# A change to a kernel

A Trainium2 kernel in Tile. Each change is traced through the code before it is run; then its result is given, and at the end why.

## The inputs

From the reference program:

~~~python
D_MODEL = 1024
BATCH = 1
SEQ = 1024
DEPTH = 1
CHUNK = 64
Q_BLOCK = 128
MEM_LEN = 256
EPS = 1e-6
MLA_HEADS = 4
MLA_Q_RANK = 256
MLA_KV_RANK = 128
MLA_NOPE = 64
MLA_ROPE = 32
MLA_V = 128
ROPE_THETA = 10000.0
FOX_HEADS = 4
FOX_DIM = 64
CHK_HEADS = 4
CHK_DIM = 64
CHK_LEFT = 8
BAND = (CHK_LEFT + 1) * CHUNK
REL_MAX = 128
REL_SIZE = (CHUNK - 1) + REL_MAX + 1
A_WIDTH = MLA_HEADS * MLA_V
B_WIDTH = FOX_HEADS * FOX_DIM
C_WIDTH = CHK_HEADS * CHK_DIM
MIX_WIDTH = A_WIDTH + B_WIDTH + C_WIDTH
IN_SIZES = (MLA_Q_RANK, MLA_KV_RANK, MLA_ROPE,
            B_WIDTH, B_WIDTH, B_WIDTH, FOX_HEADS,
            C_WIDTH, C_WIDTH, C_WIDTH)
IN_WIDTH = sum(IN_SIZES)
IN_SPLIT_POINTS = tuple(int(v) for v in np.cumsum(IN_SIZES)[:-1])
CROSS_HEADS = 4
CROSS_DIM = 128
CROSS_WIDTH = CROSS_HEADS * CROSS_DIM
FFN_HIDDEN = ((-(-(8 * D_MODEL) // 3) + 255) // 256) * 256
DEPTH_2 = 2
N_A = DEPTH_2 // 2
N_B = DEPTH_2 - N_A
EXPAND = 2
A_WIDTH_2 = EXPAND * D_MODEL
def setup_inputs(seed=0):
    out = dict(first_inputs(seed))
    for name, value in second_inputs(seed + 1).items():
        if name != "x":
            out[name + "_2"] = value
    return out
def setup_inputs(seed=0):
    import zlib
    import numpy as np
    out = dict(_drawn_inputs(seed))
    spreads = {}
    factors = {'norm_cross': 8.0,
     'norm_mem': 8.0,
     'norm_g_2': 4.283,
     'ada_b_2': 3.867,
     'a_scale_2': 3.146,
     'kv_norm_g_2': 8.0,
     'kv_ada_b_2': 8.0,
     'b_sinks_2': 50.548,
     'rel_bias_2': 3.385}
    for name, (base, spread) in spreads.items():
        noise = np.random.default_rng([zlib.crc32(name.encode()), seed]).standard_normal(out[name].shape)
        drawn = base * np.exp(spread * noise) if base else spread * noise
        out[name] = jnp.asarray(drawn.astype(out[name].dtype))
    for name, factor in factors.items():
        out[name] = (out[name] * factor).astype(out[name].dtype)
    return out
~~~

## The kernel

This version passes the check below. Parts that the changes do not touch are left out, as marked.

~~~python
from contextlib import ExitStack, contextmanager, nullcontext
import concourse.bass as bass
import concourse.tile as tile
from concourse import mybir
from concourse._compat import with_exitstack
F32 = mybir.dt.float32
F32R = mybir.dt.float32r
BF16 = mybir.dt.bfloat16
AF = mybir.ActivationFunctionType
ALU = mybir.AluOpType
AX = mybir.AxisListType
PSUM = bass.MemoryType.PSUM
DRAM = bass.MemoryType.DRAM
S = 1024
HW = 512
# ... lines 16 to 29 left out
def run(*gens):
    for g in gens:
        for _ in g:
            pass
def chain(*gens):
    for g in gens:
        yield from g
def weave(main, fill=None, rate=0.0, bg=(), every=1, lower=nullcontext):
    credit, n = 0.0, 0
    bg = list(bg)
    for t in main:
        yield t
        credit = min(credit + t * rate, 4.0)
        while fill is not None and credit > 0:
            with lower():
                u = next(fill, DONE)
            if u is DONE:
                fill = None
                break
            if u is None:
                break
            credit -= u
            yield u
        n += 1
        if n % every == 0:
            for g in list(bg):
                try:
                    next(g)
                except StopIteration:
                    bg.remove(g)
    for g in bg:
        run(g)
# ... lines 62 to 67 left out
def mix(main, bg, every=1):
    for n, t in enumerate(main, 1):
        yield t
        if n % every == 0:
            next(bg, None)
@with_exitstack
def tile_net(ctx: ExitStack, tc: tile.TileContext, I: dict, out: bass.AP, dbg=None):
    nc = tc.nc
    V, A, G, T = nc.vector, nc.scalar, nc.gpsimd, nc.tensor
    def dump(name, ap):
        if dbg is not None and name in dbg:
            nc.sync.dma_start(out=dbg[name], in_=ap)
    cst = ctx.enter_context(tc.tile_pool(name="cst", bufs=1))
    tmpp = ctx.enter_context(tc.tile_pool(name="tmpp", bufs=3))
    smp = ctx.enter_context(tc.tile_pool(name="smp", bufs=23))
    wp = ctx.enter_context(tc.tile_pool(name="wp", bufs=3))
# ... lines 84 to 88 left out
    lane, tmps = [None], [0]
    @contextmanager
    def on(name, priority=0):
        old, lane[0] = lane[0], name
        with tc.high_priority(priority) if priority else nullcontext():
            yield
        lane[0] = old
    def tmp(name="tmp"):
        tmps[0] += 1
        second = tmps[0] % 5 in (1, 3) if lane[0] is None else lane[0] == "fill"
        return tmpp.tile([128, 528], F32, tag="tmp2" if second else "tmp", name=name, bufs=2 if second else 3)
# ... lines 100 to 102 left out
    def wide(name="wd"):
# ... lines 104 to 123 left out
    def load_w(upto):
        while wpos[0] < min(upto, len(wlist)):
            key, src, n, _ = wlist[wpos[0]]
            raw = wp.tile([128, 1024], F32, tag="wraw", name="wraw", bufs=2)
# ... lines 128 to 131 left out
    def split_w(upto):
        while wpos[1] < min(upto, len(wlist)):
            load_w(wpos[1] + 2)
            key, src, n, own = wlist[wpos[1]]
            raw = wraw.pop(key)
            if own is not None:
                wh, wl = wown[own](), wown[own]()
            else:
                wh = wp.tile([128, 1024], F32R, tag="wh", name="wh")
# ... lines 141 to 199 left out
    plan("kv_k", I["w_kv_k"])
    plan("kv_v", I["w_kv_v"])
    for t in range(8):
        plan(("q", t), I["b_w_in"][t])
        plan(("bz", t), I["b_w_in"][8 + t])
# ... lines 205 to 210 left out
        for f in range(NPART):
            plan(("bo", f, e), I["b_w_out"][f, :, 768:1024], 256)
    def split(h, l, src):
        A.activation(out=h, in_=src, func=AF.Copy)
# ... lines 215 to 222 stand in the diff
    ident = cst.tile([128, 128], F32, name="ident")
    nc.sync.dma_start(out=ident, in_=I["k_ident"])
    vec = cst.tile([128, NVEC], F32, name="vec")
    nc.sync.dma_start(out=vec, in_=I["vec"])
    ones = cst.tile([128, 128], F32, name="ones")
    V.memset(ones, 1.0)
# ... lines 229 to 231 left out
    V.tensor_copy(out=identb, in_=ident)
    ada = cst.tile([128, 64], F32, name="ada")
# ... lines 234 to 236 left out
    class Norm:
        def __init__(self, n, width=HW, eng=None, scale=None):
            self.n, self.width, self.eng, self.acc = n, width, eng or V, None
            self.scale = scale
        def add(self, a, i=0):
            kw = {} if self.scale is None else {"scale": self.scale(i)}
            if self.acc is None:
                self.acc = tmpp.tile([128, HW], F32, tag="acc", name="acc", bufs=3)[:, :self.width]
                A.activation(out=self.acc, in_=a, func=AF.Square, **kw)
                return
            sq = tmp("sq")[:, :self.width]
            A.activation(out=sq, in_=a, func=AF.Square, **kw)
            self.eng.tensor_tensor(out=self.acc, in0=self.acc, in1=sq, op=ALU.add)
        def total(self):
# ... lines 251 to 257 stand in the diff
        def per_token(self, cols, rows):
            r = rsqrt(self.total(), self.n)
            V.tensor_copy(out=cols, in_=r)
            spread(r, rows)
# ... lines 262 to 265 left out
        V.tensor_scalar(out=v, in0=ss, scalar1=1.0 / n, scalar2=eps, op0=ALU.mult, op1=ALU.add)
        return v
    def power(v):
        r = small(v.shape[-1], "nr")
        G.tensor_tensor(out=r, in0=v, in1=half[:, :v.shape[-1]], op=ALU.pow)
        return r
    def spread(r, o=None):
# ... lines 273 to 280 stand in the diff
        return o
    def apply_norm(a, r, gain, h, l, shift=None, eng=None):
        xn = tmp("xn")[:, :r.shape[-1]]
        (eng or V).tensor_tensor(out=xn, in0=a, in1=r, op=ALU.mult)
        if shift is None:
            A.activation(out=h, in_=xn, func=AF.Copy, scale=gain)
            V.scalar_tensor_tensor(out=l, in0=xn, scalar=gain, in1=h.bitcast(F32), op0=ALU.mult, op1=ALU.subtract)
        else:
            A.activation(out=xn, in_=xn, func=AF.Identity, scale=gain, bias=shift)
            split(h, l, xn)
    def g_apply(aps, r, gains, X, shifts=None, k0=0):
        for i, a in enumerate(aps):
            apply_norm(a, r, gains(i), X[0][:, k0 + i, :], X[1][:, k0 + i, :], None if shifts is None else shifts(i))
            yield 0.0
    def order(nf, tail=2):
# ... lines 296 to 298 left out
        t = list(range(max(nf - tail, 0), nf))
        return o + [(f, 0) for f in t] + [(f, 1) for f in t]
    def g_dense(wsel, seq, kt, X, evac, ps_of=None, k0=0, first=None):
        first = first or (lambda f: wsel(f)[0])
        for f, hf in seq:
            key, off = wsel(f)
            wh, wl = getw(key)
            ps = (ps_of or wide)()
            Xh, Xl = X[hf]
            for k in range(kt):
                sl = slice(off + k * 128, off + (k + 1) * 128)
                mm3(ps, wh[:, sl], wl[:, sl], Xh[:, k0 + k, :], Xl[:, k0 + k, :], k == 0, k == kt - 1)
                if k == kt - 1:
                    evac(f, hf, ps)
                if k == min(1, kt - 1):
                    ahead(first(f))
                yield 0.65
# ... lines 316 to 333 left out
    keep = keepst.enter_context(tc.tile_pool(name="keep", bufs=1))
# ... lines 335 to 344 left out
    xp = xist.enter_context(tc.tile_pool(name="xin", bufs=1))
    X = [(xp.tile([128, 8, HW], F32R, name=f"xih{hf}"), xp.tile([128, 8, HW], F32R, name=f"xil{hf}"))
# ... lines 347 to 350 left out
    def g_raw(src, n, gain, h, l, nm, cols, rows):
        w = HW // n
        for q in range(8 // n):
            t = ring.tile([128, n, w], F32, tag="ring", name="ring", bufs=RING)
            nc.sync.dma_start(out=t, in_=src(q))
            for e in range(n):
                k = q * n + e
                A.activation(out=h[:, k, :], in_=t[:, e, :], func=AF.Copy, scale=vc(gain, k))
                V.scalar_tensor_tensor(out=l[:, k, :], in0=t[:, e, :], scalar=vc(gain, k), in1=h[:, k, :].bitcast(F32),
# ... lines 360 to 365 stand in the diff
        yield from g_raw(lambda q: I["xT"][:, q:q + 1, hs(hf)], 1, "norm_mix", *X[hf], Norm(1024, eng=G),
                         rxt[:, 4 * hf:4 * hf + 4], rx[:, hs(hf)])
        V.tensor_tensor(out=rope[0:64, hs(hf)], in0=rope[0:64, hs(hf)], in1=rx[0:64, hs(hf)], op=ALU.mult)
        yield 0.0
    def evac_in(f, hf, ps):
        if f == 0:
            V.tensor_tensor(out=kpe[64:96, hs(hf)], in0=ps[0:32], in1=rope[0:32, hs(hf)], op=ALU.mult)
            t = tmp("rt")
            V.tensor_tensor(out=t[64:96, :HW], in0=ps[32:64], in1=rope[32:64, hs(hf)], op=ALU.mult)
            V.tensor_tensor(out=kpe[64:96, hs(hf)], in0=kpe[64:96, hs(hf)], in1=t[64:96, :HW], op=ALU.add)
            V.tensor_tensor(out=lf[64:68, hs(hf)], in0=ps[64:68], in1=rx[64:68, hs(hf)], op=ALU.mult)
            A.activation(out=lf[64:68, hs(hf)], in_=lf[64:68, hs(hf)], func=AF.Identity, bias=vc("f_bias")[64:68])
        elif f <= 3:
            V.tensor_tensor(out=cq[:, f - 1, hs(hf)], in0=ps, in1=rx[:, hs(hf)], op=ALU.mult)
        else:
            t = tmp("qkev")
            V.scalar_tensor_tensor(out=t[:, :HW], in0=ps, scalar=0.125 if f in (4, 5, 8, 9) else 1.0, in1=rx[:, hs(hf)],
                                   op0=ALU.mult, op1=ALU.mult)
            nc.sync.dma_start(out=d_qk[f - 4, :, hs(hf)], in_=t[:, :HW])
    def g_latent_norm():
        for hf in range(2):
            nm = Norm(256)
# ... lines 388 to 393 stand in the diff
                               (cqh[:, :, hs(hf)], cql[:, :, hs(hf)]))
            nm = Norm(128)
            nm.add(cq[:, 2, hs(hf)])
            yield 0.0
            r = nm.rstd()
# ... lines 399 to 401 left out
    def g_setup(pool):
# ... lines 403 to 410 left out
        V.tensor_copy(out=on33, in_=z33)
        V.tensor_copy(out=on33[0:1], in_=ones[0:1])
        V.tensor_copy(out=on33[32:33], in_=ones[0:1])
        yield 0.0
        ta = ya[:, 3, :]
        one4 = ones[64:68, 0:1]
        A.activation(out=ta[64:68], in_=lf[64:68], func=AF.Abs)
        yield 0.0
        V.tensor_copy(out=maskb, in_=mk)
        A.activation(out=ta[64:68], in_=ta[64:68], func=AF.Exp, scale=-1.0)
# ... lines 421 to 424 left out
        A.activation(out=ta[64:68], in_=ta[64:68], func=AF.Ln, bias=one4)
        bv = pool.tile([4, 384], F32, name="bv")
        V.tensor_copy(out=bv, in_=psb[:4, :384])
        V.tensor_scalar(out=bv, in0=bv, scalar1=psb[:4, 0:1], scalar2=None, op0=ALU.subtract)
        nc.sync.dma_start(out=d_bc, in_=bv.rearrange("h (o t) -> h o t", o=1).to_broadcast([4, 128, 384]))
        yield 0.0
        V.scalar_tensor_tensor(out=ta[64:68], in0=lf[64:68], scalar=0.0, in1=ta[64:68], op0=ALU.min, op1=ALU.subtract)
        V.tensor_scalar(out=ta[64:68], in0=ta[64:68], scalar1=-1.0, scalar2=None, op0=ALU.mult)
# ... lines 433 to 435 left out
        V.tensor_tensor_scan(out=lf[64:68], data0=one4.to_broadcast([4, S]), data1=ta[64:68], initial=0.0, op0=ALU.mult, op1=ALU.add)
# ... lines 437 to 442 left out
    def g_in_v(b):
        w = [getw(("in_v", b, 0)), getw(("in_v", b, 1))]
        for st in range(8):
            Xh, Xl = X[st // 4]
            tk = slice((st % 4) * 128, (st % 4) * 128 + 128)
            ps = wide()[:, :256]
            for k in range(8):
                wh, wl = w[k // 4]
# ... lines 451 to 464 left out
    with tc.tile_pool(name="ring", bufs=1) as ring:
# ... lines 466 to 481 left out
        run(weave(g_dense(inw, [(3, 0), (3, 1)], 8, X, evac_in), bg=[gm], every=2))
    seq = [(f, hf) for f in range(4, 12) for hf in range(2)]
    with tc.tile_pool(name="aset", bufs=1) as aset:
# ... lines 485 to 491 left out
        for i, (ps, o, bias) in enumerate(segs):
# ... lines 493 to 504 left out
        for i, (ps, o, _) in enumerate(segs):
# ... lines 506 to 511 left out
        V.reciprocal(out=sm[:, 0:1], in_=sm[:, 0:1])
# ... lines 513 to 585 left out
    def heads_attend(pool, heads, scale_of, scores, items_of, out_of, prep, late, live_max=4):
        tiles, bg = {}, [None, None]
# ... lines 588 to 592 left out
        def exps(row, st):
            segs, K, j0, nm = st
# ... lines 595 to 624 left out
        A.activation(out=t[a, :w], in_=ps[b, :w], func=AF.Copy)
        V.tensor_tensor(out=dst, in0=ps[a, :w], in1=t[a, :w], op=ALU.add)
    yb, yc = ya[:, 0:2, :], ya[:, 2:4, :]
    with tc.tile_pool(name="at", bufs=1, side="right") as at:
# ... lines 629 to 679 left out
        def mla_scores(h, b):
            (qh, ql), (kh, kl) = mq[h], mk_[h]
            K = 128 * (b + 1)
            qs = slice(b * 128, b * 128 + 128)
            segs, t = [], 0.0
            for o in range(0, K, 512):
# ... lines 686 to 689 left out
                last = o + w == K
# ... lines 691 to 715 left out
        def g_ckv():
            for f in range(8):
                wh, wl = getw(("ckv", f))
                ps = mmtile()[:, :256]
                for st in range(1 if f < 4 else 2):
                    for k in range(8):
                        sl = slice(k * 128, (k + 1) * 128)
                        if f < 4:
                            mm3(ps, wh[:, sl], wl[:, sl], mh[:, k, :], ml[:, k, :], k == 0, k == 7)
                        else:
                            tk = slice(st * 128, st * 128 + 128)
                            mm3(ps[:, tk], mh[:, k, tk], ml[:, k, tk], wh[:, sl], wl[:, sl], k == 0, k == 7)
                t = tmp("ckev")
# ... lines 729 to 731 left out
                else:
                    for st in range(2):
                        tk = slice(st * 128, st * 128 + 128)
                        A.activation(out=t[:, tk], in_=ps[:, tk], func=AF.Copy, scale=rmt[:, st:st + 1])
                    nc.sync.dma_start(out=d_cv[:, f - 4, :], in_=t[:, :256])
                yield 2.6
        def ysplit():
            return [[keep8("Y" + e, F32R).rearrange("p (a b) -> p a b", a=4) for e in "hl"] for hf in range(2)]
        def g_ynorm(src, nk, k0, Y):
            for hf in range(2):
                nm = Norm(nk * 128)
# ... lines 743 to 748 stand in the diff
        def g_wo(key, nf, kt, seq, src, dst, Y):
            t = {}
            def load(i):
                if i < len(seq):
                    f, hf = seq[i]
                    t[seq[i]] = tmpp.tile([128, HW], F32, tag="acc", name="xt", bufs=3)
# ... lines 755 to 761 left out
            yield from g_dense(lambda f: ((key, f // nf), (f % nf) * kt * 128), seq, kt, Y, evac, mmtile)
        fhf = [(f, hf) for f in range(8) for hf in range(2)]
        ops64 = {}
        def prep64(h):
# ... lines 766 to 770 left out
            vr = tmp("vr")[:, :HW].rearrange("p (t d) -> p t d", t=8)
# ... lines 772 to 796 left out
        def scores64(ps, h, qs, ks, more=()):
# ... lines 798 to 803 left out
        def fox_scores(h, b):
            K = 128 * (b + 1)
# ... lines 806 to 837 left out
        def chk_scores(h, b):
            j0 = max(0, b - 4)
            K = 128 * (b + 1 - j0)
# ... lines 841 to 871 left out
        def g_fill():
# ... lines 873 to 877 left out
            Y = ysplit()
            with tc.high_priority(-LOWER):
                run(g_ynorm(ya, 4, 0, Y))
            yield 0.2
            yield from g_wo("o_a", 2, 4, fhf, I["xT"], d_y1, Y)
            while ndone[0] < 32:
                yield None
            Y = ysplit()
            with tc.high_priority(-LOWER):
                run(g_ynorm(yb, 2, 4, Y))
            yield 0.2
            yield from g_wo("o_b", 4, 2, fhf, d_y1, d_x, Y)
# ... lines 890 to 892 left out
        lane[0] = "main"
        run(weave(heads_attend(at, range(12), lambda h: sc96 if h < 4 else 1.0,
                               lambda h, b: SCORES[h // 4](h, b), items_of, out_of, prep, start64, 5), fill, 0.5, lower=lambda: on("fill", LOWER)))
        lane[0] = None
        Y = ysplit()
        gy = g_ynorm(yc, 2, 6, Y)
        run(weave(fill, bg=[gy], every=2))
        run(gy)
    yast.close()
# ... lines 902 to 915 stand in the diff
        def __init__(self, norm=True, gate=None, eng=None, raw=None):
            self.nm = [Norm(1024, eng=eng), Norm(1024, eng=eng)] if norm else None
            self.gate, self.raw = gate, raw
        def __call__(self, f, hf, ps):
            if self.gate is None:
                V.tensor_tensor(out=xt(f, hf), in0=xt(f, hf), in1=ps, op=ALU.add)
            else:
                V.scalar_tensor_tensor(out=xt(f, hf), in0=ps, scalar=self.gate(f), in1=xt(f, hf),
                                       op0=ALU.mult, op1=ALU.add)
            if self.nm is not None:
                self.nm[hf].add(xt(f, hf), f)
            if self.raw is not None:
                self.raw(f, hf)
    def raw_split(f, hf, gains, X):
        A.activation(out=X[hf][0][:, f, :], in_=xt(f, hf), func=AF.Copy, scale=gains(f))
        V.scalar_tensor_tensor(out=X[hf][1][:, f, :], in0=xt(f, hf), scalar=gains(f),
# ... lines 932 to 936 left out
    def g_norm(nm, hf, gains, X, shifts=None):
        r = nm.rstd()
        yield 0.0
        yield from g_apply([xt(k, hf) for k in range(8)], r, gains, X, shifts)
    seqA, seqB = [(f, 0) for f in range(8)], [(f, 1) for f in range(8)]
    owc = lambda f: (("o_c", f // 4), (f % 4) * 256)
    X = [Xtile(), Xtile()]
    gn = lambda i: vc("norm_cross", i)
# ... lines 945 to 952 stand in the diff
    with tc.tile_pool(name="cr", bufs=1) as cr:
        q = [(cr.tile([128, 4, HW], F32R, name=f"cqh{hf}"), cr.tile([128, 4, HW], F32R, name=f"cql{hf}"))
             for hf in range(2)]
        sc128 = 128.0 ** -0.5
        def evac_q(f, hf, ps):
            t = tmp("qn")[:, :HW]
            V.tensor_tensor(out=t, in0=ps, in1=rq[hf], op=ALU.mult)
            split(q[hf][0][:, f, :], q[hf][1][:, f, :], t)
        cks, cvs = {}, {}
        def load_ck(h):
            t = tmp("ldk")[:, :256]
            nc.sync.dma_start(out=t, in_=d_ck[:, h, :])
            return t
        def load_cv(h):
            t = tmp("ldv")[:, :256].rearrange("p (a b) -> p a b", a=2)
            nc.sync.dma_start(out=t, in_=d_cv[:, h, :].rearrange("p (a b) -> p a b", a=2))
            return t
        def split_ck(h, t):
            cks[h] = [cr.tile([128, 256], F32R, tag=f"ck{e}", name="ck", bufs=2) for e in range(2)]
            split(*cks[h], t)
        def split_cv(h, t):
            cvs[h] = [cr.tile([128, 2, 128], F32R, tag=f"cv{e}", name="cv", bufs=2) for e in range(2)]
            split(*cvs[h], t)
        def g_cross_half(hf, Xo):
# ... lines 977 to 994 left out
            def exps(row, st):
# ... lines 996 to 1000 left out
                for e in range(2):
                    A.activation(out=pt[:, 2 * b2 + e, :], in_=ps[:, e * 256:e * 256 + 256], func=AF.Exp,
                                 bias=mx[:, e:e + 1], scale=sc128, accum_out=sm[:, e:e + 1])
# ... lines 1004 to 1019 left out
            def head(row, before):
# ... lines 1021 to 1025 left out
                elif (h, 1) not in ld and b2 == 1:
# ... lines 1027 to 1029 left out
                    if ck is not None:
# ... lines 1031 to 1034 left out
        run(g_dense(cqw, [(0, 0), (1, 0), (0, 1), (1, 1)], 8, X, evac_q, first=lambda f: ("cq", 0)))
        split_ck(0, load_ck(0))
        run(g_dense(cqw, [(2, 0), (2, 1), (3, 0)], 8, X, evac_q))
        Xo = [Xtile(), None]
        rest = g_dense(cqw, [(3, 1)], 8, X, evac_q, mmtile)
        ga = weave(g_cross_half(0, Xo[0]), rest, 1.0)
        run(ga)
        run(rest)
        Xo[1] = Xtile()
        cow = [lambda f, e=e: (("co", f // 2, e), (f % 2) * 512) for e in range(2)]
        res = Residual()
        coA = g_dense(cow[0], seqA, 4, Xo, res, mmtile)
        run(weave(g_cross_half(1, Xo[1]), coA, 0.75))
# ... lines 1048 to 1056 stand in the diff
        cact = ff.tile([128, 8], F32, name="cact", bufs=1)
        A.activation(out=cact, in_=vc("c_2", 0, 8), func=AF.Silu)
        def g_modulation(ch):
            acc = ff.tile([128, 1024], F32, tag="wide", name="aacc", bufs=6)
            raws = {}
            def load(k):
                if k < 8:
                    raws[k] = ff.tile([128, 1024], F32, tag="wide", name="araw", bufs=6)
                    nc.sync.dma_start(out=raws[k], in_=I["ada_w"][ch, k])
            load(0)
            load(1)
            yield 0.0
# ... lines 1069 to 1075 stand in the diff
                load(k + 2)
                yield 0.0
            for h in range(2):
                tp = tptile("adt")
                for j in range(4):
                    T.transpose(tp[:, j * 128:(j + 1) * 128], acc[:, (4 * h + j) * 128:(4 * h + j + 1) * 128], ident)
                yield 0.4
                V.tensor_reduce(out=ada[:, ch * 8 + h * 4:ch * 8 + h * 4 + 4],
                                in_=tp.rearrange("p (a b) -> p a b", a=4), op=ALU.add, axis=AX.X)
                yield 0.0
        def g_gu(c, H):
            for jj in range(2):
                j = 2 * c + jj
                sg = {}
                def evac_g(f, hf, ps):
                    sg[hf] = tmp("sg")[:, :HW]
# ... lines 1092 to 1094 left out
                def evac_u(f, hf, ps):
# ... lines 1096 to 1098 left out
                    split(H[0][:, jj, hf, :], H[1][:, jj, hf, :], sg[hf])
                for part in ((((0, 0),), ((0, 1),)) if c == 0 else (((0, 0), (0, 1)),)):
                    yield from g_dense(lambda f: (("gate", j), 0), part, 8, X, evac_g, wide, first=lambda f: ("gate", j))
                    yield from g_dense(lambda f: (("up", j), 0), part, 8, X, evac_u, wide,
                                       first=lambda f: ("gate" if c == 0 else "up", j))
# ... lines 1104 to 1119 left out
        mods = chain(*[g_modulation(ch) for ch in range(8)])
        Hs = []
        for c in range(NCH):
            Hs.append(Htile())
            if c == 0:
# ... lines 1125 to 1127 left out
                for hf in range(2):
                    gr = g_apply([xt(k, hf) for k in range(8)], rf[hf], gf, X[hf])
                    run(weave(take(gu, 16), bg=[gr], every=2))
                run(gu)
            else:
                run(mix(g_gu(c, Hs[c]), mods, 5))
            if 1 <= c < NCH - 1:
                run(mix(g_down(c - 1, seqA + seqB, add), mods, 3))
        run(mods)
        V.tensor_tensor(out=ada[:, 0:48], in0=ada[:, 0:48], in1=vc("ada_b_2", 0, 48), op=ALU.add)
        V.tensor_tensor(out=ada[:, 48:64], in0=ada[:, 48:64], in1=vc("kv_ada_b_2", 0, 16), op=ALU.add)
        for (so, gname, gi) in ((8, "norm_g_2", 0), (32, "norm_g_2", 8), (56, "kv_norm_g_2", 0)):
            V.scalar_tensor_tensor(out=ada[:, so:so + 8], in0=ada[:, so:so + 8], scalar=1.0, in1=vc(gname, gi, 8),
                                   op0=ALU.add, op1=ALU.mult)
        sums = [(Norm(1024), Norm(1024, eng=G, scale=lambda i: vc("final_norm", i))) for _ in range(2)]
        gg = smp.tile([128, 8], F32, tag="gg", name="gg", bufs=1)
        V.tensor_tensor(out=gg, in0=vc("final_norm", 0, 8), in1=ada[:, 8:16], op=ALU.mult)
        def add_sums(f, hf, ps):
            add(f, hf, ps)
# ... lines 1147 to 1152 stand in the diff
            x5.append(power(v[0]))
            yield 0.0
            yield from g_apply([xt(k, hf) for k in range(8)], r2, lambda i: gg[:, i:i + 1], Xo,
                               lambda i: ada[:, i:i + 1])
        def g_x5(hf, x5):
            r1 = spread(x5[hf])
            yield 0.0
            for k in range(8):
                V.scalar_tensor_tensor(out=xt(k, hf), in0=xt(k, hf), scalar=vc("final_norm", k), in1=r1,
# ... lines 1162 to 1164 left out
        X, x5 = [Xtile(), None], []
        run(weave(g_down(9, seqB, add_sums, 2), bg=[g_two_norms(0, X[0], x5)]))
        X[1] = Xtile()
    dump("x3", x)
    with tc.tile_pool(name="pl", bufs=1) as pl:
# ... lines 1170 to 1174 left out
        def evac_u(win, f, hf, ps):
            u = tmp("u")
# ... lines 1177 to 1197 left out
            split(Ph[:, f, hs(hf)], Pl[:, f, hs(hf)], u[:, 16:528])
        sz = {}
        def evac_z(f, hf, ps):
            sz[f, hf] = pl.tile([128, HW], F32, tag="sz", name="sz", bufs=4)
            A.activation(out=sz[f, hf], in_=ps, func=AF.Silu)
        def g_group(g, s, e, halves, Y):
            wh, wl = getw(("grp", g * 2 + s, e))
            for hf in halves:
                for jj in range(2):
                    py = wide()
                    for k in range(4):
                        sl = slice((jj * 4 + k) * 128, (jj * 4 + k + 1) * 128)
                        mm3(py, wh[:, sl], wl[:, sl], Ph[:, k, hs(hf)], Pl[:, k, hs(hf)], k == 0, k == 3)
                    z = sz.pop((jj, hf))
                    V.scalar_tensor_tensor(out=z, in0=py, scalar=vc("a_scale_2", g * 4 + s * 2 + jj), in1=z,
                                           op0=ALU.mult, op1=ALU.mult)
                    split(Y[0][:, jj, hf, :], Y[1][:, jj, hf, :], z)
                    ahead(("grp", g * 2 + s, e))
                    yield 2.6
        def g_aout(g, s, e, seq, Y, evac):
            w = [getw(("aout", g * 4 + s * 2 + jj, e)) for jj in range(2)]
            for f, hf in seq:
                sl = slice(f * 128, (f + 1) * 128)
                ps = wide()
                for jj in range(2):
                    mm3(ps, w[jj][0][:, sl], w[jj][1][:, sl], Y[0][:, jj, hf, :], Y[1][:, jj, hf, :], jj == 0, jj == 1)
                evac(f, hf, ps)
# ... lines 1225 to 1230 stand in the diff
            if g == 0:
                useq = [(0, 0), (1, 0), (0, 1), (1, 1)] + useq[4:]
            gu = g_dense(lambda f: (("u", g * 4 + f), 0), useq, 8, X, lambda f, hf, ps: evac_u(win, f, hf, ps), wide,
                         first=(lambda f: ("u", 0 if f < 2 else f)) if g == 0 else None)
            if g == 0:
                run(mix(gu, chain(g_two_norms(1, X[1], x5), g_x5(0, x5), g_x5(1, x5)), 1))
# ... lines 1237 to 1239 left out
            for s in range(2):
                last = (g, s) == (3, 1)
                Y = [pl.tile([128, 2, 2, HW], F32R, tag=f"Y{e}", name="Y") for e in "hl"]
                for e, halves in enumerate(((0,), (1,)) if last else ((0, 1),)):
# ... lines 1244 to 1264 stand in the diff
    k1 = [kv.tile([128, S], F32R, name=f"k1{i}") for i in range(2)]
    k2 = kv.tile([128, S], F32R, name="k2")
    vv = kv.tile([128, 8, 2, 128], F32R, name="vv")
    snk = kv.tile([128, 16], F32, name="snk")
    nc.sync.dma_start(out=snk, in_=I["b_sinks_2"].to_broadcast([128, 16]))
    with tc.tile_pool(name="sset", bufs=1) as sset:
# ... lines 1271 to 1276 left out
        def evac_k(f, hf, ps):
# ... lines 1278 to 1284 left out
        def evac_v(f, hf, ps):
            vt[hf] = tmp("vt")[:, :HW]
            A.activation(out=vt[hf], in_=ps, func=AF.Copy)
        def v_tokens(hf):
            tp = tptile("vtp")
            v = vt.pop(hf)
            for j in range(4):
                T.transpose(tp[:, j * 128:(j + 1) * 128], v[:, j * 128:(j + 1) * 128], ident)
            t4 = slice(4 * hf, 4 * hf + 4)
# ... lines 1294 to 1325 stand in the diff
        def evac_sq(t, hf, ps):
            hi, lo = hl(t)
            q1 = [sw.tile([128, HW], F32R, tag="q1", name="q1", bufs=7) for _ in range(2)]
            qs_[t, hf] = q1
            for e in range(2):
                r = slice(64 * e, 64 * e + 64)
                A.activation(out=q1[e][hi], in_=ps[r], func=AF.Copy, scale=0.125)
                V.scalar_tensor_tensor(out=q1[e][lo], in0=ps[r], scalar=0.125, in1=q1[e][hi].bitcast(F32),
                                       op0=ALU.mult, op1=ALU.subtract)
        def evac_sz(t, hf, ps):
            zs_[t, hf] = tmpp.tile([128, HW], F32, tag="acc", name="zs", bufs=3)
            A.activation(out=zs_[t, hf], in_=ps, func=AF.Tanh, scale=0.5)
            V.scalar_tensor_tensor(out=zs_[t, hf], in0=zs_[t, hf], scalar=1.0, in1=ps, op0=ALU.add, op1=ALU.mult)
# ... lines 1339 to 1348 stand in the diff
                bsts[t] = sw.tile([128, 2, 256], F32, tag="bst", name="bst", bufs=2)
                nc.sync.dma_start(out=bsts[t], in_=bass.AP(
                    tensor=d_bs.tensor, offset=d_bs.offset + 2 * t * 128 * 384 + 127,
                    ap=[[383, 128], [128 * 384, 2], [1, 256]]))
        def s_scores(row):
            t, b = row
            kvh = t // 4
            hi, lo = hl(t)
# ... lines 1357 to 1359 left out
            K = 128 * (b + 1 - k0)
            ps = sctile()
            for e in range(2):
                o = ps[:, e * 256:e * 256 + K]
                T.matmul(o, lhsT=q1[e][:, qs], rhs=k1[kvh][:, k0 * 128:k0 * 128 + K], start=True, stop=False)
                T.matmul(o, lhsT=q1[e][hi, qs], rhs=k2[hi, k0 * 128:k0 * 128 + K], start=False, stop=True)
# ... lines 1366 to 1368 left out
        def s_max(row, handle):
            t, b = row
            psv, K = handle
            mx, nm, es = small(2, "mx"), small(2, "nm"), small(2, "es")
            sk = snk[:, 2 * t:2 * t + 2]
            for e in range(2):
                V.tensor_tensor_reduce(out=psv[:, e, :], in0=psv[:, e, :], in1=bsts[t][:, e, 256 - K:256], scale=1.0,
# ... lines 1376 to 1379 left out
        def s_exp(row, st):
            psv, K, nm, es = st
# ... lines 1382 to 1432 left out
        gate = Residual(norm=False, gate=lambda f: ada[:, 40 + f:41 + f])
        def g_load_o(ks):
            todo = [(hf, k) for hf in range(2) for k in ks]
            ld = {}
            for i in range(len(todo) + 2):
# ... lines 1438 to 1441 left out
                if i >= 2:
                    hf, k = todo[i - 2]
                    split(Yx[hf][0][:, k, :], Yx[hf][1][:, k, :], ld.pop(i - 2))
                    yield 0.6
        def g_final_fill():
            yield from g_load_o(range(6))
            yield from g_dense(lambda f: (("bo", f, 2), 0), [(f, hf) for f in range(NPART) for hf in range(2)], 6, Yx, gate, two)
            yield from g_load_o(range(6, 7))
        def g_stream():
            for t in range(1, 8):
                while cur[0] < t - 1:
                    yield None
                for u in g_qz(t):
# ... lines 1455 to 1458 left out
            Yx.extend([Xtile(), Xtile()])
            yield from g_final_fill()
        cur, ready = [0], [0]
        def s_head(row, before):
            t, b = row
            if before and b == 0 and (cur[0] < t or t == 0):
                cur[0] = t
                while ready[0] < t:
                    next(stream)
# ... lines 1468 to 1474 stand in the diff
        run(stream)
        gate = Residual(gate=lambda f: ada[:, 40 + f:41 + f])
        def g_out(hf):
# ... lines 1478 to 1483 stand in the diff
                t = tmp("fo")[:, :HW]
                V.scalar_tensor_tensor(out=t, in0=xt(k, hf), scalar=vc("final_g_2", k), in1=r, op0=ALU.mult, op1=ALU.mult)
                nc.sync.dma_start(out=out[:, k, hs(hf)], in_=t)
                yield 0.0
        run(g_out(0))
        run(mix(g_out(1), g_fin(0), 4))
        run(g_fin(1))
    xres.close()
    xst.close()
def _layout(inp):
# ... lines 1494 to 1497 left out
    def ft(w, kt=None):
        K, F = w.shape
# ... lines 1500 to 1502 left out
    def col(v):
        return v.reshape(-1, 128).T
    x, mem = a["x"][0], a["mem"][0]
    r["xT"] = x.T.reshape(8, 128, S).transpose(1, 0, 2)
    r["memT"] = mem.T.reshape(8, 128, 256).transpose(1, 0, 2)
    w = a["w_in"][0]
    cuts = np.cumsum([256, 128, 32, 256, 256, 256, 4, 256, 256])
    wq, wkv, wkr, fq, fk, fv, wf, cqw, ckw, cvw = np.split(w, cuts, axis=1)
# ... lines 1511 to 1577 left out
def kernel(**inputs):
# ... lines 1579 to 1583 left out
    for name, a in _layout(inputs).items():
        arrays[f"in_{name}"] = a
        aps[name] = nc.dram_tensor(f"in_{name}", a.shape, F32, kind="ExternalInput").ap()
# ... lines 1587 to 1591 left out
~~~

## The check

Each version is built for the chip and then run in the instruction-level simulator with its race detector on. The run must end, and the outputs must be finite and agree with the reference within bounds. A version can fail by a data race, a semaphore race, a deadlock, NaN or inf, wrong values, a read of memory that it has not written, or a refusal by the build. The simulator fills memory that was never written with NaN and refuses most reads of bytes that still belong to an earlier tile. Tile gives a tile its slot at its first write; tiles of one tag take their slots in the order in which the code first writes them, while other ready work may be reordered; a deadlock over slots is found when the kernel is built.

## Change 1, to the kernel above

~~~diff
--- before.py
+++ after.py
@@ -215,8 +215,21 @@
         V.tensor_tensor(out=l, in0=src, in1=h.bitcast(F32), op=ALU.subtract)
     def gcopy(out, src):
         G.tensor_scalar(out=out, in0=src.bitcast(F32), scalar1=1.0, scalar2=1.0, op0=ALU.mult, op1=ALU.mult)
+    pins = []
+    slack = [99, 99]
+    P_IN = P_LAT = P_Y = P_QA = P_QB = P_FA = P_FB = P_TA = P_TB = P_KA = P_KB = P_OA = P_OB = 99, 99
+    P_Y, P_TA, P_TB = (5, 7), (6, 12), (6, 12)
+    def pin(ins, n):
+        if lane[0] is None and n < 99:
+            pins.append([n, ins.ins])
     def mm3(ps, wh, wl, xh, xl, start, stop):
-        T.matmul(ps, lhsT=wh, rhs=xh, start=start, stop=False)
+        ins = T.matmul(ps, lhsT=wh, rhs=xh, start=start, stop=False)
+        for p in list(pins):
+            p[0] -= 1
+            if p[0] < 0:
+                pins.remove(p)
+                tc.add_manual_dep(ins.ins, p[1].name, mybir.DependencyInfo(
+                    mybir.DependencyClass.NoSync, mybir.DependencyReason.DATA), reason="pin")
         T.matmul(ps, lhsT=wl, rhs=xh, start=False, stop=False)
         T.matmul(ps, lhsT=wh, rhs=xl, start=False, stop=stop)
     A.preload_act_table_set("natural_log_exp_and_others")
@@ -251,7 +264,8 @@
             n = self.width // 128
             ps = (mmtile if lane[0] == "fill" else tptile)("ssq")[:, :n]
             for j in range(n):
-                T.matmul(ps[:, j:j + 1], lhsT=self.acc[:, j * 128:(j + 1) * 128], rhs=ones[:, 0:1], start=True, stop=True)
+                ins = T.matmul(ps[:, j:j + 1], lhsT=self.acc[:, j * 128:(j + 1) * 128], rhs=ones[:, 0:1], start=True, stop=True)
+            pin(ins, slack[0])
             return ps
         def rstd(self):
             return spread(rsqrt(self.total(), self.n))
@@ -273,8 +287,9 @@
         w = r.shape[-1] * 128
         ps = (mmtile if lane[0] == "fill" else tptile)("spr")[:, :w]
         for j in range(r.shape[-1]):
-            T.matmul(ps[:, j * 128:(j + 1) * 128], lhsT=r[:, j:j + 1].to_broadcast([128, 128]), rhs=ident,
-                     start=True, stop=True)
+            ins = T.matmul(ps[:, j * 128:(j + 1) * 128], lhsT=r[:, j:j + 1].to_broadcast([128, 128]), rhs=ident,
+                           start=True, stop=True)
+        pin(ins, slack[1])
         if o is None:
             o = tmpp.tile([128, HW], F32, tag="rs", name="rs", bufs=2)[:, :w]
         A.activation(out=o, in_=ps, func=AF.Copy)
@@ -360,6 +375,7 @@
                                        op0=ALU.mult, op1=ALU.subtract)
                 nm.add(t[:, e, :])
             yield 0.0
+        slack[:] = P_IN
         nm.per_token(cols, rows)
         yield 0.0
     def g_x(hf):
@@ -388,6 +404,7 @@
             for k in range(2):
                 nm.add(cq[:, k, hs(hf)])
             yield 0.0
+            slack[:] = P_LAT
             r = nm.rstd()
             yield 0.0
             yield from g_apply([cq[:, k, hs(hf)] for k in range(2)], r, lambda i: vc("q_norm", i),
@@ -743,6 +760,7 @@
                 for k in range(nk):
                     nm.add(src[:, k, hs(hf)])
                     yield 0.0
+                slack[:] = P_Y
                 r = nm.rstd()
                 yield 0.0
                 yield from g_apply([src[:, k, hs(hf)] for k in range(nk)], r, lambda i: vc("out_norm", k0 + i), Y[hf])
@@ -902,14 +920,17 @@
     fixst.close()
     lfst.close()
     xst, xres = ExitStack(), ExitStack()
-    Xp = xst.enter_context(tc.tile_pool(name="Xp", bufs=2, side="right"))
+    Xp = xst.enter_context(tc.tile_pool(name="Xp", bufs=1, side="right"))
     xpool = xres.enter_context(tc.tile_pool(name="xpool", bufs=1, side="right"))
     x = xpool.tile([128, 8, S], F32, name="x")
     for hf in range(2):
         for q in range(4):
             nc.sync.dma_start(out=x[:, 2 * q:2 * q + 2, hs(hf)], in_=d_x[:, 2 * q:2 * q + 2, hs(hf)])
-    def Xtile():
-        return (Xp.tile([128, 8, HW], F32R, tag="Xh", name="Xh"), Xp.tile([128, 8, HW], F32R, tag="Xl", name="Xl"))
+    slot = [0]
+    def Xtile(i=None):
+        if i is None:
+            i, slot[0] = slot[0] % 2, slot[0] + 1
+        return tuple(Xp.tile([128, 8, HW], F32R, tag=f"X{e}{i}", name=f"X{e}") for e in "hl")
     def xt(k, hf):
         return x[:, k, hs(hf)]
     class Residual:
@@ -945,8 +966,10 @@
     res, rq = Residual(eng=G, raw=lambda f, hf: raw_split(f, hf, gn, X)), []
     oc0 = lambda f: ("o_c", 0)
     run(g_dense(owc, seqA, 2, Y, res, wide, first=oc0))
+    slack[:] = P_QA
     rq.append(res.nm[0].rstd())
     run(g_dense(owc, seqB, 2, Y, res, wide, first=oc0))
+    slack[:] = P_QB
     rq.append(res.nm[1].rstd())
     keepst.close()
     dump("x1", x)
@@ -1048,9 +1071,11 @@
         run(coA)
         X = [Xtile(), None]
         gf = lambda i: vc("norm_ffn", i)
+        slack[:] = P_FA
         rf = [res.nm[0].rstd(), None]
         run(weave(g_dense(cow[1], seqB, 4, Xo, res), bg=[g_raw_split(0, gf, X)], every=4))
         X[1] = Xtile()
+        slack[:] = P_FB
         rf[1] = res.nm[1].rstd()
     dump("x2", x)
     with tc.tile_pool(name="ff", bufs=2) as ff:
@@ -1069,7 +1094,8 @@
             for k in range(8):
                 raw = raws.pop(k)
                 if k == 0:
-                    V.tensor_scalar(out=acc, in0=raw, scalar1=cact[:, 0:1], scalar2=None, op0=ALU.mult)
+                    tc.keep_in_program_order(
+                        V.tensor_scalar(out=acc, in0=raw, scalar1=cact[:, 0:1], scalar2=None, op0=ALU.mult))
                 else:
                     V.scalar_tensor_tensor(out=acc, in0=raw, scalar=cact[:, k:k + 1], in1=acc,
                                            op0=ALU.mult, op1=ALU.add)
@@ -1147,6 +1173,7 @@
             for nm in sums[hf]:
                 nm.add(xt(f, hf), f)
         def g_two_norms(hf, Xo, x5):
+            slack[:] = P_TB if hf else P_TA
             v = [mean(nm.total(), 1024, e) for nm, e in zip(sums[hf], (EPS, 0.0))]
             V.scalar_tensor_tensor(out=v[1], in0=v[0], scalar=EPS, in1=v[1], op0=ALU.mult, op1=ALU.add)
             r2 = spread(power(v[1]))
@@ -1225,6 +1252,16 @@
                 ahead(("aout", g * 4 + s * 2, e))
                 yield 1.3
         gate = Residual(norm=False, gate=lambda f: ada[:, 16 + f:17 + f])
+        def g_two_inputs(hf, r, outs):
+            for k in range(8):
+                xn = tmp("xr")[:, :HW]
+                V.tensor_tensor(out=xn, in0=xt(k, hf), in1=r[hf], op=ALU.mult)
+                for Xo, go, so in outs:
+                    xs = tmp("xs")[:, :HW]
+                    A.activation(out=xs, in_=xn, func=AF.Identity, scale=ada[:, go + k:go + k + 1],
+                                 bias=ada[:, so + k:so + k + 1])
+                    split(Xo[0][:, k, :], Xo[1][:, k, :], xs)
+                    yield 0.0
         for g in range(4):
             win = 2 << g
             useq = [(f, hf) for f in range(4) for hf in range(2)]
@@ -1244,21 +1281,16 @@
                     if last:
                         rg = Residual(gate=lambda f: ada[:, 16 + f:17 + f]) if e == 0 else rg
                     zseq = [(jj, hf) for jj in range(2) for hf in halves]
-                    gz = chain(
-                        g_dense(lambda f: (("z", g * 4 + s * 2 + f, e), 0), zseq, 8, X, evac_z, wide),
-                        g_group(g, s, e, halves, Y),
-                        g_aout(g, s, e, [(f, hf) for hf in halves for f in range(8)], Y, rg if last else gate))
+                    gz = g_dense(lambda f: (("z", g * 4 + s * 2 + f, e), 0), zseq, 8, X, evac_z, wide)
+                    gy = chain(g_group(g, s, e, halves, Y),
+                               g_aout(g, s, e, [(f, hf) for hf in halves for f in range(8)], Y, rg if last else gate))
                     if last and e == 1:
-                        XA = Xtile()
-                        r = [None, None]
-                        def g_kvnorm(hf, Xo):
-                            r[hf] = rg.nm[hf].rstd()
-                            yield 0.0
-                            yield from g_apply([xt(k, hf) for k in range(8)], r[hf], lambda i: ada[:, 56 + i:57 + i], Xo,
-                                               lambda i: ada[:, 48 + i:49 + i])
-                        run(mix(gz, g_kvnorm(0, XA), 2))
+                        r = [rg.nm[0].rstd(), None]
+                        run(gz)
+                        XA, XL = Xtile(0), Xtile(1)
+                        run(weave(gy, bg=[g_two_inputs(0, r, ((XA, 56, 48), (XL, 32, 24)))]))
                     else:
-                        run(gz)
+                        run(gz, gy)
     dump("x6", x)
     pool_split[0] = True
     kv = ctx.enter_context(tc.tile_pool(name="kv", bufs=1))
@@ -1294,32 +1326,19 @@
             src = tp.rearrange("p (t h d) -> p t h d", t=4, h=2)
             A.activation(out=vv[:, t4, :, 0:64], in_=src, func=AF.Copy)
             V.tensor_tensor(out=vv[:, t4, :, 64:128], in0=src, in1=vv[:, t4, :, 0:64].bitcast(F32), op=ALU.subtract)
-        XB = Xtile()
-        X = [XA, XB]
+        r[1] = rg.nm[1].rstd()
         kw = lambda f: ("kv_k", 0)
         vw = lambda f: ("kv_v", 0)
         kw0 = lambda f: "kv_k"
         psb = optile("psb")
         T.matmul(psb[:16, :384], lhsT=rbs, rhs=ohs, start=True, stop=True)
-        gB = g_kvnorm(1, XB)
-        next(gB)
-        kva = chain(g_dense(kw, [(0, 0)], 8, X, evac_k, first=kw0), g_dense(vw, [(0, 0)], 8, X, evac_v, first=kw0))
-        run(mix(kva, gB, 1))
-        run(gB)
+        X = [XA, None]
+        run(g_dense(kw, [(0, 0)], 8, X, evac_k, first=kw0), g_dense(vw, [(0, 0)], 8, X, evac_v, first=kw0))
         bv = sset.tile([16, 384], F32, name="bv")
         V.tensor_tensor(out=bv, in0=psb[:16, :384], in1=mks, op=ALU.add)
         nc.sync.dma_start(out=d_bs, in_=bv.rearrange("h (o t) -> h o t", o=1).to_broadcast([16, 128, 384]))
-        XA = Xtile()
-        gl = lambda hf, Xo: g_apply([xt(k, hf) for k in range(8)], r[hf], lambda i: ada[:, 32 + i:33 + i], Xo,
-                                    lambda i: ada[:, 24 + i:25 + i])
-        glA = gl(0, XA)
-        kvb = chain(g_dense(kw, [(0, 1)], 8, X, evac_k, first=kw0), g_dense(vw, [(0, 1)], 8, X, evac_v, first=kw0))
-        run(mix(kvb, glA, 1))
-        run(glA)
-        v_tokens(0)
-        v_tokens(1)
-        XB = Xtile()
-        X = [XA, XB]
+        XB = Xtile(0)
+        X = [XL, XB]
     with tc.tile_pool(name="sw", bufs=1) as sw:
         qs_, zs_ = {}, {}
         hl = lambda t: (slice(64, 128), slice(0, 64)) if t >= 4 else (slice(0, 64), slice(64, 128))
@@ -1339,10 +1358,14 @@
         def two():
             turn[0] += 1
             return mmtile() if turn[0] % 2 else sctile()
+        def g_q(t, hf, first=None):
+            return g_dense(lambda f: (("q", t), 0), [(t, hf)], 8, X, evac_sq, two, first=lambda f: first or ("q", t))
+        def g_z(t, hf):
+            return g_dense(lambda f: (("bz", t), 0), [(t, hf)], 8, X, evac_sz, two, first=lambda f: ("q", t))
         def g_qz(t):
             for hf in range(2):
-                yield from g_dense(lambda f: (("q", t), 0), [(t, hf)], 8, X, evac_sq, two, first=lambda f: ("q", t))
-                yield from g_dense(lambda f: (("bz", t), 0), [(t, hf)], 8, X, evac_sz, two, first=lambda f: ("q", t))
+                yield from g_q(t, hf)
+                yield from g_z(t, hf)
         bsts = {}
         def bst_load(t):
             if t < 8:
@@ -1468,7 +1491,13 @@
                 bst_load(t + 1)
         stream = g_stream()
         bst_load(0)
-        run(mix(g_qz(0), gl(1, XB), 1))
+        run(weave(g_q(0, 0, "kv_k"), bg=[g_two_inputs(1, r, ((XB, 56, 48),))]))
+        run(g_dense(kw, [(0, 1)], 8, X, evac_k, first=kw0), g_dense(vw, [(0, 1)], 8, X, evac_v, first=kw0))
+        X[1] = XB = Xtile(0)
+        run(weave(g_z(0, 0), bg=[g_two_inputs(1, r, ((XB, 32, 24),))]))
+        v_tokens(0)
+        v_tokens(1)
+        run(g_q(0, 1), g_z(0, 1))
         run(weave(g_attend(sw, [(t, b) for t in range(8) for b in range(8)], s_scores, s_max, s_exp, s_norm, s_items, 4,
                            s_head),
                   stream, 2.0))
@@ -1478,6 +1507,7 @@
             yield from g_dense(lambda f: (("bo", f, hf), 0), [(f, hf) for f in range(NPART, 8)], 8, Yx, gate, wide)
             yield from g_dense(lambda f: (("bo", f, hf), 0), [(f, hf) for f in range(NPART)], 2, Yx, gate, wide, 6)
         def g_fin(hf):
+            slack[:] = P_OB if hf else P_OA
             r = gate.nm[hf].rstd()
             yield 0.0
             for k in range(8):
~~~

### Trace

1. The hunks in order.
 - `pins`, `slack`, `pin`, and `mm3` adding NoSync edges: PE ordering only.
 - `total` and `spread` keep the last `ins` and pin it.
 - `slack[:]` settings before several norms.
 - `Xp`: bufs=1 with tags Xh0, Xh1, Xl0, Xl1, and `Xtile(i)`.
 - `tc.keep_in_program_order` around the k == 0 op of `g_modulation`.
 - New `g_two_inputs` writes XA, XL and XB through `tmp` tiles.
 - The last pass of group 3 is split into `gz` and `gy`.
 - In `sset`, only half 0 of k and v runs. Half 1 and `v_tokens` move into `sw`.
 - `g_q` and `g_z` are split out of `g_qz`.

2. Can the pins form a cycle? `pin` stores `[n, ins.ins]`. `mm3` decrements each entry and, once it is below 0, calls `tc.add_manual_dep(ins.ins, p[1].name, ...)`. The later matmul is the from-instruction and the pinned one the target, so the edge makes the later wait for the earlier. With `P_TA = (6, 12)`, the seventh `mm3` follows the ones-matmul and the thirteenth follows the spread. Every such edge points back in program order. NoSync is enough because both are PE instructions, whose matmuls run in program order. No data edge is replaced.

3. Can a pin close a loop through slots? A pinned matmul may wait for a PSUM slot, an `acc` slot or a `small` slot. For those norm tiles the printed releasers stand earlier in the code. `spread` also needs an `rs` slot (bufs=2): in `mix(gu, chain(g_two_norms(1, ...), g_x5(0, ...), g_x5(1, ...)))` the third `rs` tile needs r2 released, and r2's readers in `g_apply` were emitted before it. The slack left at (6, 12) also applies to `rg.nm[0].rstd()` and `rg.nm[1].rstd()`; both are emitted after their accumulations. `g_fin` sets 99, which records nothing. In the fill, `lane[0]` is "fill", so `pin` does nothing; the final `g_ynorm(yc, ...)` runs with lane None and (5, 7), again backward edges only.

4. Xtile slots. The space is unchanged: formerly 2 tags × 2 buffers, now 4 tags × 1, each 8 × 512 × 4 = 16 KiB, 64 KiB per partition. The printed calls go X 0,1; Xo 0,1; ffn X 0,1; pool X 0,1. Each reuse comes where a two-buffer rotation would reuse. For example `Xo = [Xtile(), None]` follows (3,0), the last read of X[0], and `Xo[1]` follows `run(rest)`, the last read of X[1].

5. The explicit slots. In the last pass `run(gz)` emits all z matmuls, which read X[1] (slot 1), before `Xtile(0), Xtile(1)`. After it, `g_group` reads Ph and Y, and `g_aout` reads Y. XL in slot 1 is therefore written after the old reads in code. Next, `XB = Xtile(0)` replaces XA. XA's readers are k and v (0,0), run in `sset`; XB's first write is later, in `sw`. Then `X[1] = XB = Xtile(0)` comes after k and v (0,1) have read the first XB. From there X = [XL, second XB], which `g_z`, `g_q` and the stream read. `Yx.extend([Xtile(), Xtile()])` takes both slots after the stream's q work; swapped parity would still give two distinct tiles.

6. Are the values right? (56, 48) is the old kv pair and (32, 24) the old `gl` pair. `g_two_inputs(0)` reads `xt(k, 0)`, whose last residual add came in the e == 0 pass; the woven `g_aout` changes half 1 only. `r[1]` is set after `run(weave(gy, ...))`, so `rg.nm[1]` is complete. `r[hf]` is read lazily, but `r[1]` exists before `g_two_inputs(1)`. Both `rs` tiles fit bufs=2, and no printed `spread` intervenes before the last read of `r[1]`. The Identity activation with [128,1] scale and bias is what `apply_norm` issued, now into `xs` because `xn` is needed twice. Operands are SBUF F32 and legal.

7. Weights. wh has 3 slots, and the plan order is kv_k, kv_v, (q,0), (bz,0). The new order of use is kv_k, kv_v, q0, kv_k, kv_v, bz0, q0, bz0. Does anything evict kv_k before its second use? `g_q(0, 0, "kv_k")` gives `first or ("q", t)` = "kv_k", so `ahead` stays anchored at kv_k; kv_k, kv_v and q0 fill exactly three slots. The fourth, bz0, is wanted only in `g_z(0, 0)`, after both kv uses are emitted. There the anchor is ("q", 0): q0, bz0, q1, again three, and q0 survives for `g_q(0, 1)`. The bodies of `ahead` and `getw` are left out; the anchors match the window.

8. `tmp` tiles: vt[0] is now held from `sset` until `v_tokens(0)`, across 16 + 16 `tmp` tiles of two `g_two_inputs(1, ...)` runs, with vt[1] held over the second 16. `tmp2` has 2 slots and `tmp` 3. If both vt fall in `tmp2`, the next `tmp2` write must wait for `v_tokens`, which stands later in the code. Does that lock? `v_tokens` needs only vt, ident, a `tptile` and vv. It reads nothing of the second XB and first-writes no `tmp` tile, and ready work may be reordered ahead of a blocked first write. The matmuls of `g_z(0, 0)` in front of it read XL and bz0, also independent of that XB. With both in `tmp`, xn takes the last slot and xs waits for the same release, which is again free to come. The tag map of `tptile` is left out; the printed dependencies give no cycle.

9. The move out of `sset`. `evac_v` uses `tmp` and `vt`; `v_tokens` uses `tptile`, ident and vv (pool kv, still open). `psb` is read by the `bv` op inside `sset`. The body of `evac_k` is left out, so whether it touches an `sset` tile is undecidable here. `wide` is used inside `sw` by `g_out` already. All k1, k2 and vv writes precede `g_attend` in code, and Tile tracks them.

10. Correction to step 8: in the two-output case xn lives across two xs tiles. With the 2,1,2,1,1 tag pattern, three consecutive tiles take at most two of `tmp2` or two of `tmp`. The `sq` tiles woven in from `rg` release through earlier work, so these fit as well.

11. `keep_in_program_order` wraps one Vector op and adds ordering only; nothing printed sets it against a dependency. Removed names (`g_kvnorm`, `gl`, `glA`, `gB`, `kva`, `kvb`) have no printed use left.

12. Weighing: no printed line gives a certain fault. The riskiest new access is the second read of kv_k's and kv_v's wh tiles after q0 has been loaded, closed by the "kv_k" anchor of `g_q(0, 0, "kv_k")`. Next comes the long hold of vt, closed by the independence of `v_tokens`. A slot deadlock is the remaining way to fail; the forecast is a pass.

Verdict before the run: it passes the check (chance of passing: 73 in 100).

### Result

The version passed the check.

## Why change 1 passed

A near version read memory that it had not written, or went out of bounds:

~~~text
RuntimeError: Attempt to read data for sbuf tensor Xh_16810 (id: 2001) accessed memory that's potentially conflicting with
  - Xh_12570 (line 930, id: 1604)
~~~

From that version to this one:

~~~diff
--- before.py
+++ after.py
@@ -921,5 +921,5 @@
     lfst.close()
     xst, xres = ExitStack(), ExitStack()
-    Xp = xst.enter_context(tc.tile_pool(name="Xp", bufs=2, side="right"))
+    Xp = xst.enter_context(tc.tile_pool(name="Xp", bufs=1, side="right"))
     xpool = xres.enter_context(tc.tile_pool(name="xpool", bufs=1, side="right"))
     x = xpool.tile([128, 8, S], F32, name="x")
@@ -927,6 +927,9 @@
         for q in range(4):
             nc.sync.dma_start(out=x[:, 2 * q:2 * q + 2, hs(hf)], in_=d_x[:, 2 * q:2 * q + 2, hs(hf)])
-    def Xtile():
-        return (Xp.tile([128, 8, HW], F32R, tag="Xh", name="Xh"), Xp.tile([128, 8, HW], F32R, tag="Xl", name="Xl"))
+    slot = [0]
+    def Xtile(i=None):
+        if i is None:
+            i, slot[0] = slot[0] % 2, slot[0] + 1
+        return tuple(Xp.tile([128, 8, HW], F32R, tag=f"X{e}{i}", name=f"X{e}") for e in "hl")
     def xt(k, hf):
         return x[:, k, hs(hf)]
@@ -1285,6 +1288,6 @@
                         r = [rg.nm[0].rstd(), None]
                         run(gz)
-                        XA, XL = Xtile(), Xtile()
-                        run(mix(gy, g_two_inputs(0, r, ((XA, 56, 48), (XL, 32, 24))), 1))
+                        XA, XL = Xtile(0), Xtile(1)
+                        run(weave(gy, bg=[g_two_inputs(0, r, ((XA, 56, 48), (XL, 32, 24)))]))
                     else:
                         run(gz, gy)
@@ -1335,5 +1338,5 @@
         V.tensor_tensor(out=bv, in0=psb[:16, :384], in1=mks, op=ALU.add)
         nc.sync.dma_start(out=d_bs, in_=bv.rearrange("h (o t) -> h o t", o=1).to_broadcast([16, 128, 384]))
-        XB = Xtile()
+        XB = Xtile(0)
         X = [XL, XB]
     with tc.tile_pool(name="sw", bufs=1) as sw:
@@ -1489,11 +1492,8 @@
         stream = g_stream()
         bst_load(0)
-        gB = g_two_inputs(1, r, ((XB, 56, 48),))
-        run(mix(g_q(0, 0, "kv_k"), gB, 1))
-        run(gB)
+        run(weave(g_q(0, 0, "kv_k"), bg=[g_two_inputs(1, r, ((XB, 56, 48),))]))
         run(g_dense(kw, [(0, 1)], 8, X, evac_k, first=kw0), g_dense(vw, [(0, 1)], 8, X, evac_v, first=kw0))
-        XB = Xtile()
-        X[1] = XB
-        run(mix(g_z(0, 0), g_two_inputs(1, r, ((XB, 32, 24),)), 1))
+        X[1] = XB = Xtile(0)
+        run(weave(g_z(0, 0), bg=[g_two_inputs(1, r, ((XB, 32, 24),))]))
         v_tokens(0)
         v_tokens(1)
~~~

The likeliest place to break was the fill of `XA` and `XL` beside the last group. `g_two_inputs` with two outputs yields 8 × 2 = 16 times, each after one `split`. `gy` yields only 10 times there: `g_group` with halves `(1,)` yields 2, `g_aout` 8.

The near version ran `mix(gy, g_two_inputs(0, ...), 1)`. `mix` does `next(bg, None)` once per yield of `gy` and stops with it, so 10 splits were written, `k` 0 to 4 of both tiles. `k` 5 to 7 stayed unwritten. The next matmuls on `XA`, those of `g_dense(kw, [(0, 0)], 8, X, evac_k, first=kw0)`, read all eight `k` of it. The message refuses a read of `Xh_16810` over bytes of the earlier `Xh_12570`; both come from the one `return` in `Xtile`, so that they are `XA` and its slot's former tenant is likely, not named.

This version runs `weave(gy, bg=[...])`, whose closing `for g in bg:` / `run(g)` emits the other 6 splits. The deciding rule, that bytes never rewritten still belong to the earlier tile, rests on the description of the check, and the message fits it; the yield counts come from the code. Whether the new slot tags were also needed, no run shows: not run.

On a chip. No chip run of this version is shown, and a pass in the simulator leaves that open.

The trace in hindsight. No step decided it: none counted the 16 yields of `g_two_inputs` against the 10 of `gy`, or cited the closing loop of `weave`. Step 6 checked operands and ordering for half 0, not that all eight `k` get written. Step 5 soundly closed the slot order, which the near message does not single out.

One incomplete phrase: step 5, "`g_group` reads Ph and Y". It reads `Ph`, `Pl`, `sz`, the `grp` weights and `a_scale_2`, and writes `Y` through `split`, which reads back only the high part just written; neither `X` slot is touched, so the slot argument stands.

Step 7 rests on the left-out bodies of `ahead` and `getw`, step 9 on that of `evac_k`, and step 11's "adds ordering only" is a guess about the builder. The pass settles the doubts of steps 7 to 9 for this build and simulation.

To carry over. When a generator that fills tiles is woven beside another, count the yields of both and check whether the combinator runs the leftover to the end before the tiles are read.
